# A change to a kernel

A Trainium2 kernel in raw Bass. Each change is traced through the code before it is run; then its result is given, and at the end why.

## The inputs

From the reference program:

~~~python
D_MODEL = 1024
BATCH = 1
SEQ = 1024
DEPTH = 1
CHUNK = 64
Q_BLOCK = 128
A_HEADS = 8
A_HEAD_DIM = 64
B_Q_HEADS = 16
B_KV_HEADS = 2
B_GROUP = B_Q_HEADS // B_KV_HEADS
B_HEAD_DIM = 64
WINDOW = 128
WINDOW_CHUNKS = WINDOW // CHUNK
NUM_BUCKETS = 32
MAX_DISTANCE = 128
TOTAL_HEADS = A_HEADS + B_Q_HEADS
D_FF = 4 * D_MODEL
DEEPNORM_ALPHA = (2 * DEPTH) ** 0.25
DEEPNORM_BETA = (8 * DEPTH) ** -0.25
LN_EPS = 1e-5
NEG_INF = -1e30
A_QK_WIDTH = A_HEADS * 2 * A_HEAD_DIM
A_V_WIDTH = A_HEADS * 2 * A_HEAD_DIM
B_Q_WIDTH = B_Q_HEADS * B_HEAD_DIM
B_KV_WIDTH = B_KV_HEADS * B_HEAD_DIM
IN_WIDTH = 2 * A_QK_WIDTH + A_V_WIDTH + B_Q_WIDTH + 2 * B_KV_WIDTH + 2 * D_MODEL
kernel_name = 'hybrid_diffattn_swa_sink_gated_deepnorm'
_drawn_inputs = setup_inputs
def setup_inputs(seed: int = 0) -> dict:
    key = jax.random.key(seed)
    ks = jax.random.split(key, 24)
    nrm = jax.random.normal
    f_in = D_MODEL ** -0.5
    col_scale = jnp.concatenate([
        jnp.ones((2 * A_QK_WIDTH,)), jnp.full((A_V_WIDTH,), DEEPNORM_BETA),
        jnp.ones((B_Q_WIDTH + B_KV_WIDTH,)), jnp.full((B_KV_WIDTH,), DEEPNORM_BETA),
        jnp.ones((2 * D_MODEL,))]) * f_in
    return {
        'x': nrm(ks[0], (BATCH, SEQ, D_MODEL)),
        'ln_in_g': 1.0 + 0.02 * nrm(ks[1], (D_MODEL,)),
        'ln_in_b': 0.02 * nrm(ks[2], (D_MODEL,)),
        'rel_bias': 0.5 * nrm(ks[3], (NUM_BUCKETS, TOTAL_HEADS)),
        'w_in': nrm(ks[4], (DEPTH, D_MODEL, IN_WIDTH)) * col_scale,
        'lambda_q1': 0.1 * nrm(ks[5], (DEPTH, A_HEAD_DIM)),
        'lambda_k1': 0.1 * nrm(ks[6], (DEPTH, A_HEAD_DIM)),
        'lambda_q2': 0.1 * nrm(ks[7], (DEPTH, A_HEAD_DIM)),
        'lambda_k2': 0.1 * nrm(ks[8], (DEPTH, A_HEAD_DIM)),
        'subln_g': 1.0 + 0.02 * nrm(ks[9], (DEPTH, 2 * A_HEAD_DIM)),
        'sinks': 0.5 * nrm(ks[10], (DEPTH, B_Q_HEADS)),
        'w_branch_a': nrm(ks[11], (DEPTH, A_V_WIDTH, D_MODEL)) * (DEEPNORM_BETA * A_V_WIDTH ** -0.5),
        'w_branch_b': nrm(ks[12], (DEPTH, B_Q_WIDTH, D_MODEL)) * (DEEPNORM_BETA * B_Q_WIDTH ** -0.5),
        'w_out': nrm(ks[13], (DEPTH, D_MODEL, D_MODEL)) * (DEEPNORM_BETA * f_in),
        'ln1_g': 1.0 + 0.02 * nrm(ks[14], (DEPTH, D_MODEL)),
        'ln1_b': 0.02 * nrm(ks[15], (DEPTH, D_MODEL)),
        'w_ff1': nrm(ks[16], (DEPTH, D_MODEL, D_FF)) * (DEEPNORM_BETA * f_in),
        'w_ff2': nrm(ks[17], (DEPTH, D_FF, D_MODEL)) * (DEEPNORM_BETA * D_FF ** -0.5),
        'ln2_g': 1.0 + 0.02 * nrm(ks[18], (DEPTH, D_MODEL)),
        'ln2_b': 0.02 * nrm(ks[19], (DEPTH, D_MODEL)),
    }
def setup_inputs(seed=0):
    import zlib
    import numpy as np
    out = dict(_drawn_inputs(seed))
    spreads = {}
    factors = {'lambda_q1': 200.0,
     'lambda_k1': 5.041,
     'lambda_q2': 7.362,
     'lambda_k2': 8.0,
     'subln_g': 26.971,
     'sinks': 200.0,
     'w_branch_b': 14.882,
     'ln1_g': 7.881,
     'ln1_b': 7.885,
     'ln2_g': 24.738,
     'ln2_b': 24.024}
    for name, (base, spread) in spreads.items():
        noise = np.random.default_rng([zlib.crc32(name.encode()), seed]).standard_normal(out[name].shape)
        drawn = base * np.exp(spread * noise) if base else spread * noise
        out[name] = __import__('jax').numpy.asarray(drawn.astype(out[name].dtype))
    for name, factor in factors.items():
        out[name] = (out[name] * factor).astype(out[name].dtype)
    return out
~~~

## The kernel

This version passes the check below. Parts that the changes do not touch are left out, as marked.

~~~python
import math
from contextlib import ExitStack
import numpy as np
import concourse.bass as bass
from concourse import mybir
F32 = mybir.dt.float32
F32R = mybir.dt.float32r
ALU = mybir.AluOpType
ACT = mybir.ActivationFunctionType
P = 128
SEQ = 1024
DM = 1024
KT = DM // P
NT = SEQ // P
HALF = 512
CHUNK = 64
HD = 64
A_HEADS = 8
B_HEADS = 16
B_PAIRS = B_HEADS // 2
BUCKETS = 32
D_FF = 4 * DM
FF_STEPS = D_FF // (2 * P)
ALPHA = 2.0 ** 0.25
EPS = 1e-5
MASKED = -1e30
LAMBDA_INIT = 0.2
SCALE = HD ** -0.5
LINE = 384
NEAR = 255
Q_A, K_A, V_A, Q_B, K_B, V_B, G_A, G_B = 0, 1024, 2048, 3072, 4096, 4224, 4352, 5376
TILES = ([(k, h) for h in range(A_HEADS) for k in ("qa", "ka", "va")]
         + [("kb", 0), ("vb", 0)] + [("qb", j) for j in range(B_PAIRS)]
         + [(kind, c) for kind in ("gb", "mb", "ga", "ma") for c in range(KT)]
         + [("ff", n) for n in range(2 * FF_STEPS)])
TILE = {t: n for n, t in enumerate(TILES)}
FF0 = TILE[("ff", 0)]
FREED_BY_ACT = ("va", "vb", "ga", "gb")
def freed(kind_by_act, group):
    return sum((TILES[g // 2][0] in FREED_BY_ACT) == kind_by_act for g in range(group + 1))
def count_of(kinds, group):
    return sum(TILES[g // 2][0] in kinds for g in range(group + 1))
MLP_FREED = freed(False, 2 * FF0 - 1)
BATCHES = []
for _t in range(NT):
# ... lines 46 to 58 left out
BATCH = {b: n for n, b in enumerate(BATCHES)}
SCORES = [("a", h, i, m, c) for h in range(A_HEADS) for i in range(NT) for c in range(1 + i // 4) for m in range(2)]
SCORES += [("b", j, s, m, 0) for j in range(B_PAIRS) for s in range(NT // 2) for m in range(2)]
SCORE = {s: n for n, s in enumerate(SCORES)}
HALVES = [2, 1, 1, 1, 1, 2, 2, 2]
def program(nc, x, ln_in_g, ln_in_b, rel_bias, w_in, lambda_q1, lambda_k1, lambda_q2, lambda_k2, subln_g, sinks,
            w_branch_a, w_branch_b, w_out, ln1_g, ln1_b, w_ff1, w_ff2, ln2_g, ln2_b, bucket_onehot, identity, out):
    h_spill = nc.dram_tensor("h_spill", (SEQ, DM), F32, kind="Internal").ap()
    o_spill = nc.dram_tensor("o_spill", (SEQ, DM), F32, kind="Internal").ap()
    mix_spill = nc.dram_tensor("mix_spill", (KT, P, SEQ), F32, kind="Internal").ap()
    bias_line = nc.dram_tensor("bias_line", (A_HEADS + B_HEADS, LINE), F32, kind="Internal").ap()
    bias_rows = nc.dram_tensor("bias_rows", (A_HEADS + B_HEADS, P, LINE), F32, kind="Internal").ap()
    with ExitStack() as ctx:
        def sb(name, shape, dt=F32):
            return ctx.enter_context(nc.sbuf_tensor(name, shape, dt))
        def sem(name):
            return ctx.enter_context(nc.semaphore(name))
# ... lines 76 to 78 left out
        hT = [sb("hT_hi", [P, KT, SEQ], F32R), sb("hT_lo", [P, KT, SEQ], F32R)]
        res = sb("res", [P, NT, DM])
        mix = sb("mix", [P, 4, SEQ])
# ... lines 82 to 100 left out
        ln_in = [mix[:, 0, :], mix[:, 1, :]]
# ... lines 102 to 105 left out
        ln_late = [o_buf[:, :], bias_b_buf[:, :]]
# ... lines 107 to 123 left out
        neg_mean = small[:, 248:252]
# ... lines 125 to 128 left out
        banks = [ctx.enter_context(nc.psum_tensor(f"bank{i}", [P, HALF], F32)) for i in range(8)]
        GEMM, SC, TR, PV = banks[0:2], banks[2:5], banks[5:7], banks[7]
        RING = [banks[2], banks[3], banks[4], banks[7]]
# ... lines 132 to 138 left out
        gemm_done = sem("gemm_done")
# ... lines 140 to 159 left out
        std_done = sem("std_done")
        var_ready = sem("var_ready")
        ln_centred = sem("ln_centred")
        ln_gain = sem("ln_gain")
        ln_done = sem("ln_done")
# ... lines 165 to 177 left out
        merged_lo = sem("merged_lo")
        res_loaded = [sem(f"res_loaded{t}") for t in range(NT)]
        wo_loaded = [sem(f"wo_loaded{t}") for t in range(KT)]
        wo_hi = sem("wo_hi")
        wo_lo = [sem("wo_lo_pool"), sem("wo_lo_dve")]
        late_loaded = sem("late_loaded")
        ring_done = sem("ring_done")
        ring_read = sem("ring_read")
        w2_loaded = sem("w2_loaded")
# ... lines 187 to 194 left out
        dve_chain = sem("dve_chain")
        stored = sem("stored")
        y_norm = sem("y_norm")
        sq_done = sem("sq_done")
        mean_ready = sem("mean_ready")
        block = ctx.enter_context(nc.Block())
        def w_source(kind, n):
            cols = {"qa": Q_A, "ka": K_A, "va": V_A, "kb": K_B, "vb": V_B, "ga": G_A, "gb": G_B}
            if kind == "qb":
                src = w_in[0].rearrange("(t p) c -> p t c", p=P)
                return [(w_raw[:, :, g * HD:(g + 1) * HD],
                         src[:, :, Q_B + (n + 8 * g) * HD:Q_B + (n + 8 * g + 1) * HD]) for g in range(2)]
            if kind == "mb":
                return [(w_raw[g * HD:(g + 1) * HD, :, :],
                         w_branch_b[0, g * HALF:(g + 1) * HALF, n * P:(n + 1) * P].rearrange("(t p) c -> p t c", p=HD))
                        for g in range(2)]
            if kind in cols:
                src = w_in[0, :, cols[kind] + n * P:cols[kind] + (n + 1) * P]
            elif kind == "ma":
                src = w_branch_a[0, :, n * P:(n + 1) * P]
            else:
                src = w_ff1[0, :, n * P:(n + 1) * P]
            src = src.rearrange("(t p) c -> p t c", p=P)
            return [(w_raw[:, g * 4:g * 4 + 4, :], src[:, g * 4:g * 4 + 4, :]) for g in range(2)]
        def row(a):
            a = a if len(a.shape) == 1 else a[0]
            return a.partition_broadcast(P)
# ... lines 222 to 256 left out
        def _(sp):
            def load_weights(n):
                if n >= 1:
                    sp.wait_ge(w_lo_done, n)
                for dst, src in w_source(*TILES[n]):
                    sp.dma_start(dst, src).then_inc(raw_loaded, 16)
            def constants(signal, *pairs):
                for dst, src in pairs:
                    sp.dma_start(dst, src).then_inc(signal, 16)
# ... lines 266 to 283 left out
            def skewed(head, first, n):
                return bass.AP(bias_rows.tensor, head * P * LINE + NEAR + first, [[LINE - 1, P], [1, n]])
            def load_bias_a(h):
                if h >= 2:
                    sp.wait_ge(scores_read, SCORE[("a", h - 1, 0, 0, 0)])
                sp.dma_start(bias_a[:, h % 2, SEQ - 2 * P:SEQ], skewed(h, -P, 2 * P)).then_inc(bias_loaded[h % 2], 16)
            def load_bias_b(j):
                if j >= 2:
                    sp.wait_ge(scores_read, SCORE[("b", j - 1, 0, 0, 0)])
                for m in range(2):
                    sp.dma_start(bias_b[:, j % 2, m, :], skewed(A_HEADS + j + 8 * m, -CHUNK, 192)).then_inc(bias_b_loaded[j % 2], 16)
            for n in range(2, FF0):
                kind, i = TILES[n]
                load_weights(n)
                if n == 2:
                    sp.wait_ge(rows_dram[0], 16)
                    load_bias_a(0)
                    for t in range(NT):
                        sp.wait_ge(ln_done, t + 1)
                        sp.dma_start(h_spill[t * P:(t + 1) * P, :], res[:, t, :]).then_inc(spilled, 16)
                if kind == "qa" and i >= 1:
                    load_bias_a(i)
# ... lines 306 to 312 left out
                if n >= 3 and TILES[n - 3][0] == "mb":
                    c = TILES[n - 3][1]
                    sp.wait_ge(freed_dve, freed(False, 2 * (n - 3) + 1))
                    sp.dma_start(mix_spill[c], mix[:, c % 4, :]).then_inc(mix_stored[c % 4], 16)
                    if c == 0:
                        for slot in range(4):
                            sp.wait_ge(o_stored[slot], 16 * A_HEADS * NT // 4)
                    sp.dma_start(res[:, c, :], o_spill[c * P:(c + 1) * P, :]).then_inc(o_loaded[c], 16)
                if kind == "ga" and i >= 4:
                    sp.wait_ge(mix_stored[i - 4], 32)
                    sp.dma_start(mix[:, i - 4, :], mix_spill[i - 4]).then_inc(mix_loaded[i - 4], 16)
                if n >= 3 and TILES[n - 3][0] == "ma" and TILES[n - 3][1] < 4:
                    c = TILES[n - 3][1]
                    sp.wait_ge(mixed, 2 * (c + 1))
                    sp.dma_start(mix[:, c, :], mix_spill[c + 4]).then_inc(mix_loaded[c], 16)
                if kind == "ma" and i == KT - 1:
                    load_weights(n + 1)
                    for t in range(NT):
                        sp.wait_ge(merged_lo, 2 * (t + 1))
                        sp.dma_start(res[:, t, :], h_spill[t * P:(t + 1) * P, :]).then_inc(res_loaded[t], 16)
                        if t < 4:
                            sp.wait_ge(mixed, 2 * (t + 5))
                        else:
                            sp.wait_ge(wo_lo[t % 2], (t - 4) // 2 + 1)
                        sp.dma_start(mix[:, t % 4, :], w_out[0, t * P:(t + 1) * P, :]).then_inc(wo_loaded[t], 16)
                    for part in wo_lo:
                        sp.wait_ge(part, KT // 2)
                    sp.dma_start(ln_late[0], row(ln1_g)).then_inc(late_loaded, 16)
                    sp.dma_start(ln_late[1], row(ln1_b)).then_inc(late_loaded, 16)
            ff1 = w_ff1[0].rearrange("(t p) c -> p t c", p=P)
            ff2 = w_ff2[0].rearrange("(n p) c -> p n c", p=P)
            def load_step(s, tiles=2):
                row_tile, col = s * 2, [s * (2 * P) + (n + 1) * P for n in range(tiles)]
                if not isinstance(s, int):
                    row_tile, col = sp.snap(row_tile), [sp.snap(c) for c in col]
                if not isinstance(s, int) or s:
                    sp.wait_ge(w2_lo, s)
                sp.dma_start(w2_raw, ff2[:, bass.ds(row_tile, 2), :]).then_inc(w2_loaded, 16)
                for n in range(tiles):
                    sp.wait_ge(w_lo_done, s * 2 + (FF0 + n + 1))
                    for g in range(2):
                        sp.dma_start(w_raw[:, g * 4:g * 4 + 4, :], ff1[:, g * 4:g * 4 + 4, bass.ds(col[n], P)]).then_inc(raw_loaded, 16)
            load_step(0)
            sp.wait_ge(ln_done, 2 * NT)
            sp.dma_start(ln_late[0], row(ln2_g)).then_inc(late_loaded, 16)
            sp.dma_start(ln_late[1], row(ln2_b)).then_inc(late_loaded, 16)
# ... lines 359 to 370 left out
        def _(pe):
            def three(bank, lhs, rhs, start, stop):
                pe.matmul(bank, lhs[0], rhs[0], start=start, stop=False)
                pe.matmul(bank, lhs[0], rhs[1], start=False, stop=False)
                return pe.matmul(bank, lhs[1], rhs[0], start=False, stop=stop)
            def group(n, half, kts=range(KT)):
                g = 2 * n + half
                if kts[0] == 0:
                    pe.wait_ge(w_lo_done, n + 1)
                    if g >= 2:
                        act = TILES[(g - 2) // 2][0] in FREED_BY_ACT
                        pe.wait_ge(freed_act if act else freed_dve, freed(act, g - 2))
                right = y if TILES[n][0] in ("ma", "mb") else hT
                for t in kts:
                    mm = three(GEMM[g % 2][:, :], [a[:, n % 2, t, :] for a in w],
                               [a[:, t, half * HALF:(half + 1) * HALF] for a in right], t == 0, t == KT - 1)
                if kts[-1] == KT - 1:
                    mm.then_inc(gemm_done, 1)
            def transposes(batch):
                n = BATCH[batch]
                if n >= 2:
                    pe.wait_ge(tr_lo, n - 1)
                for at, src in probs_tiles(batch):
                    mm = pe.transpose(TR[n % 2][:, at * P:(at + 1) * P], src, ident[:, :])
                mm.then_inc(tr_done, 1)
            def scores(kind, h, i, c, pieces):
                units = [SCORE[(kind, h, i, m, c)] for m in range(2)]
                if units[1] >= 3:
                    pe.wait_ge(scores_read, units[1] - 2)
                for queries, keys, at in pieces:
                    for left, right in ((0, 0), (0, 1), (1, 0)):
                        for m in range(2):
                            rows = slice(m * HD, (m + 1) * HD)
                            mm = pe.matmul(SC[units[m] % 3][:, at:at + keys.stop - keys.start], q[left][rows, h % 2, queries],
                                           k[right][rows, h % 2 if kind == "a" else 0, keys], start=not (left or right), stop=left == 1)
                            if left == 1 and at == pieces[-1][2]:
                                mm.then_inc(scores_done, 1)
# ... lines 408 to 423 left out
            def attend_a(h, i):
                n = h * NT + i
                pe.wait_ge(tr_lo, BATCH[("pa", h, i, i // 4)] + 1)
                if n:
                    pe.wait_ge(pv_read, n)
                for t in range(i + 1):
                    pe.matmul(PV[:, 0:2 * P], pT[0][:, t, :], v_a[:, t, :, :], start=t == 0, stop=False)
                    mm = pe.matmul(PV[:, 0:P], pT[1][:, t, :], v_a[:, t, 0, :], start=False, stop=t == i)
                mm.then_inc(pv_done, 1)
# ... lines 433 to 437 left out
                    def block_a(c):
                        scores("a", h, i, c, [(slice(i * P, (i + 1) * P), slice(c * HALF, min((c + 1) * HALF, (i + 1) * P)), 0)])
# ... lines 440 to 506 left out
                        if (kind, c) != ("b", 0):
                            group(TILE[("g" + kind, c)], half)
                pe.wait_ge(tr_lo, BATCH[("y" + kind, NT - 1, 1)] + 1)
                for c in range(KT):
                    for half in range(2):
                        group(TILE[("m" + kind, c)], half)
            ring = 0
            pe.wait_ge(merged_lo, 2 * KT)
            for t in range(NT + 1):
                if t < NT:
                    for half in range(2):
                        if ring >= 4:
                            pe.wait_ge(ring_read, ring - 3)
                        for n in range(KT):
                            if ring == 0:
                                pe.wait_ge(wo_lo[n % 2], n // 2 + 1)
                            mm = three(RING[ring % 4][:, :], [a[:, n, t * P:(t + 1) * P] for a in hT],
                                       [a[:, n, half * HALF:(half + 1) * HALF] for a in y], n == 0, n == KT - 1)
                        mm.then_inc(ring_done, 1)
                        ring += 1
                if t >= 2:
                    pe.wait_ge(ln_done, NT + t - 1)
                    for b in range(2):
                        transposes(("h1", t - 2, b))
            def hidden(s, n, half):
                pe.wait_ge(w_lo_done, s * 2 + (FF0 + n + 1))
                pe.wait_ge(freed_dve, s * 4 + (MLP_FREED + 2 * n + half - 1))
                for t in range(KT):
                    mm = three(GEMM[half][:, :], [a[:, n, t, :] for a in w],
                               [a[:, t, half * HALF:(half + 1) * HALF] for a in hT], t == 0, t == KT - 1)
                mm.then_inc(gemm_done, 1)
            def result(s, slot):
                pe.wait_ge(u_lo, s * 4)
                pe.wait_ge(w2_lo, s)
                for g in range(2 * NT):
                    t, half = g // 2, g % 2
                    pe.wait_ge(ring_read, s * 2 * NT + (g - 3))
                    for n in range(2):
                        mm = three(RING[g % 4][:, :], [a[:, slot, n, t * P:(t + 1) * P] for a in u],
                                   [a[:, slot, n, half * HALF:(half + 1) * HALF] for a in w2], n == 0, n == 1)
                    mm.then_inc(ring_done, 1)
            for n in range(2):
                for half in range(2):
# ... lines 550 to 556 left out
            def pe_step(s, slot):
                for n in range(2):
                    for half in range(2):
                        hidden(s, n, half)
                result(s, 1 - slot)
# ... lines 562 to 567 left out
        def _(act):
            splits = [0]
            def split_weights(upto):
                while splits[0] <= min(upto, len(TILES) - 1):
                    n = splits[0]
                    act.wait_ge(raw_loaded, 32 * (n + 1))
                    if n >= 2:
                        act.wait_ge(gemm_done, 2 * (n - 1))
                    act.activation(w[0][:, n % 2], w_raw[:, :, :], ACT.Copy).then_inc(w_hi_done, 1)
                    splits[0] += 1
            def batch_hi(batch, scale=1.0):
                act.wait_ge(tr_done, BATCH[batch] + 1)
                for dst, src in batch_views(batch, 0):
                    ins = act.activation(dst, src, ACT.Copy, scale=scale)
                ins.then_inc(tr_hi, 1)
            def group_hi(n, half):
                kind, h = TILES[n]
                g = 2 * n + half
                act.wait_ge(gemm_done, g + 1)
                cols = slice(half * HALF, (half + 1) * HALF)
                src = GEMM[g % 2][:, :]
                if kind in ("qa", "qb"):
                    act.activation(q[0][:, h % 2, cols], src, ACT.Copy, scale=SCALE).then_inc(qk_hi, 1)
                elif kind in ("ka", "kb"):
                    act.activation(k[0][:, h % 2, cols], src, ACT.Copy).then_inc(qk_hi, 1)
                elif kind in ("va", "vb"):
                    act.activation(vT[:, cols], src, ACT.Copy).then_inc(freed_act, 1)
                else:
                    act.activation(res[:, h, cols], src, ACT.Sigmoid).then_inc(freed_act, 1)
            def root(n, t):
                act.wait_ge(var_ready, n + 1)
                act.activation(std[:, n % 4:n % 4 + 1], mean_var[:, 2 * (n % 4) + 1:2 * (n % 4) + 2], ACT.Sqrt, bias=eps).then_inc(std_done, 1)
                act.activation(res[:, t, :], res[:, t, :], ACT.Identity, bias=neg_mean[:, n % 4:n % 4 + 1]).then_inc(ln_centred, 1)
            def centre_last(t):
                n = 2 * NT + t
                act.wait_ge(mean_ready, t + 1)
                act.activation(res[:, t, :], res[:, t, :], ACT.Identity, bias=neg_mean[:, n % 4:n % 4 + 1]).then_inc(ln_centred, 1)
                act.wait_ge(ln_centred, n + 1)
                act.activation(mix[:, 2, :], res[:, t, :], ACT.Square, accum_out=mean_var[:, 2 * (n % 4) + 1:2 * (n % 4) + 2]).then_inc(sq_done, 1)
                act.wait_ge(sq_done, A_HEADS * NT + t + 1)
                act.activation(std[:, n % 4:n % 4 + 1], mean_var[:, 2 * (n % 4) + 1:2 * (n % 4) + 2], ACT.Sqrt, bias=eps, scale=1.0 / DM).then_inc(std_done, 1)
            act.wait_ge(eps_ready, 1)
            for t in range(NT):
                root(t, t)
                if t == 0:
                    act.wait_ge(line_done, 1)
                    act.activation(line_sb, GEMM[0][0:A_HEADS + B_HEADS, 0:LINE], ACT.Copy).then_inc(line_sb_done, 1)
                if t in (5, 7):
                    split_weights(t // 6)
# ... lines 617 to 629 left out
            def store_rows(n):
                h, i = n // NT, n % NT
                act.wait_ge(o_scaled, n + 1)
                act.dma_start(o_spill[i * P:(i + 1) * P, h * P:(h + 1) * P], o_rows[:, n % 4, :]).then_inc(o_stored[n % 4], 16)
            def out_rows(n, h, i):
                act.wait_ge(pv_read, n + 1)
                act.wait_ge(inv_ready, n + 1)
                if n >= 4:
                    act.wait_ge(o_stored[n % 4], 16 * (n // 4))
                act.activation(o_rows[:, n % 4, :], o_sum[:, n % 2, 0:P], ACT.Copy, scale=inv[:, i % 2, 0:1]).then_inc(o_scaled, 1)
                if n >= 1:
                    act.wait_ge(sq_done, n)
                act.activation(unused[:, :], o_sum[:, n % 2, 0:P], ACT.Square, scale=inv[:, i % 2, 0:1],
                               accum_out=sq_sum[:, i, h:h + 1]).then_inc(sq_done, 1)
                if n >= 1:
                    store_rows(n - 1)
            def prev_a(h, i, steps=NT):
                return (h, i - 1) if i else (h - 1, steps - 1)
# ... lines 648 to 693 left out
                    if s == 0:
                        split_weights(TILE[("qb", j)] + 2)
                    if j + 1 < B_PAIRS and s % 2:
                        group_hi(TILE[("qb", j + 1)], s // 2)
            for b in range(2):
                batch_hi(("pb", B_PAIRS - 1, NT // 2 - 1, b))
            act.wait_ge(sq_done, A_HEADS * NT)
            act.activation(sq_sum[:, :, :], sq_sum[:, :, :], ACT.Sqrt, bias=eps, scale=1.0 / P).then_inc(y_norm, 1)
            for kind in ("b", "a"):
                for c in range(KT):
                    for b in range(2):
                        batch_hi(("y" + kind, c, b), sub_g if kind == "a" else 1.0)
                    split_weights(TILE[("g" + kind, c)] + 1)
                    act.wait_ge(tr_lo, BATCH[("y" + kind, c, 1)] + 1)
                    for half in range(2):
                        group_hi(TILE[("g" + kind, c)], half)
                for c in range(KT):
                    split_weights(TILE[("m" + kind, c)] + 1)
                    if kind == "a":
                        for half in range(2):
                            act.wait_ge(mixed, 2 * c + half + 1)
                            cols = slice(half * HALF, (half + 1) * HALF)
                            act.activation(hT[0][:, c, cols], res[:, c, cols], ACT.Copy).then_inc(merged_hi, 1)
            act.wait_ge(gemm_done, 2 * TILE[("ma", KT - 1)] + 2)
            for n in range(KT):
                act.wait_ge(wo_loaded[n], 16)
                act.activation(y[0][:, n, :], mix[:, n % 4, :], ACT.Copy).then_inc(wo_hi, 1)
            for t in range(NT):
                root(NT + t, t)
                if t >= 1:
                    for b in range(2):
                        batch_hi(("h1", t - 1, b))
            for b in range(2):
                batch_hi(("h1", NT - 1, b))
            def act_step(s, slot, split=(0, 1)):
                act.wait_ge(ring_done, max(s, 1) * 2 * NT if isinstance(s, int) else s * 2 * NT)
                act.wait_ge(w2_loaded, s * 16 + 16)
                act.activation(w2[0][:, slot], w2_raw, ACT.Copy).then_inc(w2_hi, 1)
                for n in range(2):
                    if n in split:
                        act.wait_ge(gemm_done, s * 4 + 2 * (FF0 + n))
                        act.wait_ge(raw_loaded, s * 64 + 32 * (FF0 + n + 2))
                        act.activation(w[0][:, 1 - n], w_raw[:, :, :], ACT.Copy).then_inc(w_hi_done, 1)
                    for half in range(2):
                        act.wait_ge(u_full_done, s * 4 + (2 * n + half + 1))
# ... lines 739 to 750 left out
        def _(pool):
            splits = [0]
            def split_weights(upto):
                while splits[0] <= min(upto, len(TILES) - 1):
                    n = splits[0]
                    pool.wait_ge(w_hi_done, n + 1)
                    pool.tensor_tensor(w[1][:, n % 2], w_raw[:, :, :], w[0][:, n % 2].bitcast(F32), ALU.subtract).then_inc(w_lo_done, 1)
                    splits[0] += 1
            def gain(n, g, t):
                pool.wait_ge(ln_centred if n < 2 * NT else std_done, n + 1)
                pool.tensor_tensor(res[:, t, :], res[:, t, :], g, ALU.mult).then_inc(ln_gain, 1)
            def bias_a_rest(h):
                slot = h % 2
                pool.wait_ge(bias_loaded[slot], 16 * (h // 2 + 1))
                pool.tensor_copy(bias_a[:, slot, 0:SEQ - 2 * P], bias_a[:, slot, SEQ - 2 * P:SEQ - 2 * P + 1].broadcast_to([P, SEQ - 2 * P])).then_inc(bias_ready, 1)
            pool.memset(eps, EPS).then_inc(eps_ready, 1)
            pool.wait_ge(ln_in_loaded, 32)
            for t in range(NT):
                gain(t, ln_in[0], t)
                if t == 5:
                    split_weights(0)
            split_weights(1)
            for n in range(2, TILE[("gb", 1)] + 1):
                split_weights(n)
                kind, i = TILES[n]
# ... lines 776 to 778 left out
                if n == TILE[("qb", 1)]:
                    pool.wait_ge(probs_ready, A_HEADS * NT)
                    pool.wait_ge(tr_done, BATCH[("pa", A_HEADS - 1, NT - 1, 1)] + 1)
                    pool.memset(s_b[:, :, :, :, 0:CHUNK], 0.0).then_inc(sb_zero, 1)
                if j >= 0:
                    for s in range(NT // 2):
                        o = j * NT // 2 + s
                        pool.wait_ge(pv_read, A_HEADS * NT + o + 1)
                        pool.wait_ge(inv_ready, A_HEADS * NT + o + 1)
                        pool.tensor_tensor(res[:, 2 * s:2 * s + 2, j * P:(j + 1) * P].rearrange("p b (m e) -> p b m e", m=2),
                                           o_sum[:, o % 2, :].rearrange("p (b m e) -> p b m e", b=2, m=2),
                                           inv4[:, o % 2, :].rearrange("p (b m) -> p b m", b=2).unsqueeze(3).broadcast_to([P, 2, 2, HD]),
                                           ALU.mult).then_inc(o_scaled, 1)
            for n in range(TILE[("gb", 2)], TILE[("ff", 0)] + 1):
                split_weights(n)
            for n in range(0, KT, 2):
                pool.wait_ge(wo_hi, n + 1)
                pool.tensor_tensor(y[1][:, n, :], mix[:, n % 4, :], y[0][:, n, :].bitcast(F32), ALU.subtract).then_inc(wo_lo[0], 1)
            pool.wait_ge(late_loaded, 32)
            for t in range(NT):
                gain(NT + t, ln_late[0], t)
            def pool_step(s, slot, split=(0, 1)):
                pool.wait_ge(w2_hi, s + 1)
                pool.tensor_tensor(w2[1][:, slot], w2_raw, w2[0][:, slot].bitcast(F32), ALU.subtract).then_inc(w2_lo, 1)
                for n in range(2):
                    if n in split:
                        pool.wait_ge(w_hi_done, s * 2 + (FF0 + n + 2))
                        pool.tensor_tensor(w[1][:, 1 - n], w_raw[:, :, :], w[0][:, 1 - n].bitcast(F32), ALU.subtract).then_inc(w_lo_done, 1)
                    for half in range(2):
                        pool.wait_ge(u_hi, s * 4 + (2 * n + half + 1))
                        cols = slice(half * HALF, (half + 1) * HALF)
                        pool.tensor_tensor(u[1][:, slot, n, cols], u_full[:, n, cols], u[0][:, slot, n, cols].bitcast(F32),
                                           ALU.subtract).then_inc(u_lo, 1)
            pool_step(0, 0)
            pool_step(1, 1)
            with pool.Fori(1, FF_STEPS // 2 - 1) as pair:
                for slot in range(2):
                    pool_step(pair * 2 + slot, slot)
            pool_step(FF_STEPS - 2, 0)
            pool_step(FF_STEPS - 1, 1, split=(0,))
            pool.wait_ge(late_loaded, 64)
            for t in range(NT):
                gain(2 * NT + t, ln_late[0], t)
        @block.vector
        def _(dve):
            ticks = [0]
            def link(ins):
                ticks[0] += 1
                ins.then_inc(dve_chain, 1)
                dve.wait_ge(dve_chain, ticks[0])
            def batch_lo(batch, scale=None):
                dve.wait_ge(tr_hi, BATCH[batch] + 1)
                for (dst, src), (hi, _) in zip(batch_views(batch, 1), batch_views(batch, 0)):
                    if scale is None:
                        ins = dve.tensor_tensor(dst, src, hi.bitcast(F32), ALU.subtract)
                    else:
                        ins = dve.scalar_tensor_tensor(dst, src, scale, hi.bitcast(F32), ALU.mult, ALU.subtract)
                ins.then_inc(tr_lo, 1)
            def qk_lo(n, half):
                kind, h = TILES[n]
                g = 2 * n + half
                dve.wait_ge(qk_hi, count_of(("qa", "ka", "kb", "qb"), g))
                cols = slice(half * HALF, (half + 1) * HALF)
                src = GEMM[g % 2][:, :]
                dst = q if kind in ("qa", "qb") else k
                hi = dst[0][:, h % 2, cols].bitcast(F32)
                dve.scalar_tensor_tensor(dst[1][:, h % 2, cols], src, SCALE if dst is q else 1.0, hi, ALU.mult, ALU.subtract).then_inc(freed_dve, 1)
            def moments(n, t):
                s = n % 4
                for half in range(2):
                    ins = dve.bn_stats(stats[:, 6 * half:6 * half + 6], res[:, t, half * HALF:(half + 1) * HALF])
                link(ins)
                link(dve.bn_aggr(mean_var[:, 2 * s:2 * s + 2], stats))
                dve.tensor_scalar(neg_mean[:, s:s + 1], mean_var[:, 2 * s:2 * s + 1], -1.0, None, ALU.mult).then_inc(var_ready, 1)
            def norm(n, t, shift):
                s = n % 4
                dve.wait_ge(std_done, n + 1)
                link(dve.reciprocal(rstd[:, s:s + 1], std[:, s:s + 1]))
                dve.wait_ge(ln_gain, n + 1)
                dve.scalar_tensor_tensor(res[:, t, :], res[:, t, :], rstd[:, s:s + 1], shift, ALU.mult, ALU.add).then_inc(ln_done, 1)
            for t in range(NT + 2):
                if t < NT:
                    dve.wait_ge(x_loaded[t], 16)
# ... lines 862 to 992 left out
            def gated(kind, c, half, dst):
                g = 2 * TILE[(kind, c)] + half
                cols = slice(half * HALF, (half + 1) * HALF)
                dve.wait_ge(gemm_done, g + 1)
                dve.tensor_tensor(dst[:, c % 4 if dst is mix else c, cols], GEMM[g % 2][:, :], res[:, c, cols], ALU.mult).then_inc(freed_dve, 1)
            def merged_low(n):
                c, cols = n // 2, slice(n % 2 * HALF, (n % 2 + 1) * HALF)
                dve.wait_ge(merged_hi, n + 1)
                dve.tensor_tensor(hT[1][:, c, cols], res[:, c, cols], hT[0][:, c, cols].bitcast(F32), ALU.subtract).then_inc(merged_lo, 1)
            def over_norms(c):
                dve.wait_ge(o_loaded[c], 16)
                for h in range(A_HEADS):
                    z = res[:, c, h * P:(h + 1) * P]
                    ins = dve.tensor_scalar(z, z, sq_sum[:, c, h:h + 1], None, ALU.mult)
                ins.then_inc(y_rows, 1)
# ... lines 1008 to 1026 left out
            for b in range(2):
                batch_lo(("ya", KT - 1, b), sub_g)
            dve.wait_ge(freed_act, freed(True, 2 * TILE[("ga", KT - 1)] + 1))
            for c in range(KT):
                for half in range(2):
                    cols = slice(half * HALF, (half + 1) * HALF)
                    if half == 0:
                        dve.wait_ge(mix_loaded[c % 4], 16 * (c // 4 + 1))
                    gated("ma", c, half, res)
                    dve.wait_ge(freed_dve, freed(False, 2 * TILE[("ma", c)] + half))
                    dve.tensor_tensor(res[:, c, cols], res[:, c, cols], mix[:, c % 4, cols], ALU.add).then_inc(mixed, 1)
                    if c or half:
                        merged_low(2 * c + half - 1)
            merged_low(2 * KT - 1)
            for n in range(1, KT, 2):
                dve.wait_ge(wo_hi, n + 1)
                dve.tensor_tensor(y[1][:, n, :], mix[:, n % 4, :], y[0][:, n, :].bitcast(F32), ALU.subtract).then_inc(wo_lo[1], 1)
            ring = 0
            for t in range(NT):
                dve.wait_ge(res_loaded[t], 16)
                for half in range(2):
                    cols = slice(half * HALF, (half + 1) * HALF)
                    dve.wait_ge(ring_done, ring + 1)
                    dve.scalar_tensor_tensor(res[:, t, cols], res[:, t, cols], ALPHA, RING[ring % 4][:, :], ALU.mult, ALU.add).then_inc(ring_read, 1)
                    ring += 1
                dve.wait_ge(ring_read, ring)
                moments(NT + t, t)
                if t == 1:
                    dve.wait_ge(late_loaded, 32)
                if t >= 1:
                    norm(NT + t - 1, t - 1, ln_late[1])
# ... lines 1058 to 1064 left out
            def square(s, n, half):
                cols = slice(half * HALF, (half + 1) * HALF)
                k = 2 * n + half
                dve.wait_ge(gemm_done, s * 4 + (2 * FF0 + k + 1))
                if not isinstance(s, int) or s:
                    dve.wait_ge(u_lo, s * 4 + (k - 3))
                dve.tensor_scalar(u_full[:, n, cols], GEMM[half][:, :], 0.0, None, ALU.max).then_inc(freed_dve, 1)
                dve.wait_ge(freed_dve, s * 4 + (MLP_FREED + k + 1))
                dve.tensor_tensor(u_full[:, n, cols], u_full[:, n, cols], u_full[:, n, cols], ALU.mult).then_inc(u_full_done, 1)
            def dve_step(s):
                for n in range(2):
                    for half in range(2):
                        square(s, n, half)
                for g in range(2 * NT):
                    t, cols = g // 2, slice(g % 2 * HALF, (g % 2 + 1) * HALF)
                    dve.wait_ge(ring_done, s * 2 * NT + (g + 1))
                    if isinstance(s, int) and s == 1:
                        ins = dve.scalar_tensor_tensor(res[:, t, cols], res[:, t, cols], ALPHA, RING[g % 4][:, :], ALU.mult, ALU.add)
                    else:
                        ins = dve.tensor_tensor(res[:, t, cols], res[:, t, cols], RING[g % 4][:, :], ALU.add)
                    ins.then_inc(ring_read, 1)
# ... lines 1086 to 1106 left out
_INS = ['x', 'ln_in_g', 'ln_in_b', 'rel_bias', 'w_in', 'lambda_q1', 'lambda_k1', 'lambda_q2', 'lambda_k2', 'subln_g',
        'sinks', 'w_branch_a', 'w_branch_b', 'w_out', 'ln1_g', 'ln1_b', 'w_ff1', 'w_ff2', 'ln2_g', 'ln2_b']
def bucket_table():
    rel = np.arange(LINE) - NEAR
    half, exact = BUCKETS // 2, BUCKETS // 4
    n = np.abs(rel)
    far = np.log(np.maximum(n, 1).astype(np.float32) / np.float32(exact)) / np.float32(math.log(128 / exact))
    far = np.minimum(exact + (far * np.float32(half - exact)).astype(np.int32), half - 1)
    bucket = np.where(rel > 0, half, 0) + np.where(n < exact, n, far)
    return (np.arange(BUCKETS)[:, None] == bucket[None, :]).astype(np.float32)
def kernel(**inputs):
# ... lines 1118 to 1124 left out
    for name in _INS + list(constants):
        a = _np.ascontiguousarray(inputs[name] if name in inputs else constants[name])
        arrays[f"in_{name}_dram"] = a
        args.append(nc.dram_tensor(f"in_{name}_dram", a.shape, _mybir.dt.from_np(a.dtype), kind="ExternalInput").ap())
    args.append(nc.dram_tensor("out_0_dram", (1, SEQ, DM), _mybir.dt.float32, kind="ExternalOutput").ap())
# ... lines 1130 to 1133 left out
~~~

## The check

Each version is built for the chip and then run in the instruction-level simulator with its race detector on. The run must end, and the outputs must be finite and agree with the reference within bounds. A version can fail by a data race, a semaphore race, a deadlock, NaN or inf, wrong values, a read of memory that it has not written, or a refusal by the build. The simulator fills memory that was never written with NaN and refuses most reads of bytes that still belong to an earlier tile.

## Change 1, to the kernel above

~~~diff
--- before.py
+++ after.py
@@ -36,6 +36,7 @@
 TILE = {t: n for n, t in enumerate(TILES)}
 FF0 = TILE[("ff", 0)]
 FREED_BY_ACT = ("va", "vb", "ga", "gb")
+WO_POOL = (2, 4, 6)
 def freed(kind_by_act, group):
     return sum((TILES[g // 2][0] in FREED_BY_ACT) == kind_by_act for g in range(group + 1))
 def count_of(kinds, group):
@@ -198,6 +199,9 @@
         sq_done = sem("sq_done")
         mean_ready = sem("mean_ready")
         block = ctx.enter_context(nc.Block())
+        def wo_split(n):
+            by_pool = n in WO_POOL
+            return wo_lo[0 if by_pool else 1], sum((m in WO_POOL) == by_pool for m in range(n + 1))
         def w_source(kind, n):
             cols = {"qa": Q_A, "ka": K_A, "va": V_A, "kb": K_B, "vb": V_B, "ga": G_A, "gb": G_B}
             if kind == "qb":
@@ -287,6 +291,9 @@
                 if h >= 2:
                     sp.wait_ge(scores_read, SCORE[("a", h - 1, 0, 0, 0)])
                 sp.dma_start(bias_a[:, h % 2, SEQ - 2 * P:SEQ], skewed(h, -P, 2 * P)).then_inc(bias_loaded[h % 2], 16)
+            def load_residual(t):
+                sp.wait_ge(merged_lo, 2 * (t + 1))
+                sp.dma_start(res[:, t, :], h_spill[t * P:(t + 1) * P, :]).then_inc(res_loaded[t], 16)
             def load_bias_b(j):
                 if j >= 2:
                     sp.wait_ge(scores_read, SCORE[("b", j - 1, 0, 0, 0)])
@@ -328,15 +335,15 @@
                 if kind == "ma" and i == KT - 1:
                     load_weights(n + 1)
                     for t in range(NT):
-                        sp.wait_ge(merged_lo, 2 * (t + 1))
-                        sp.dma_start(res[:, t, :], h_spill[t * P:(t + 1) * P, :]).then_inc(res_loaded[t], 16)
                         if t < 4:
                             sp.wait_ge(mixed, 2 * (t + 5))
                         else:
-                            sp.wait_ge(wo_lo[t % 2], (t - 4) // 2 + 1)
+                            sp.wait_ge(*wo_split(t - 4))
                         sp.dma_start(mix[:, t % 4, :], w_out[0, t * P:(t + 1) * P, :]).then_inc(wo_loaded[t], 16)
-                    for part in wo_lo:
-                        sp.wait_ge(part, KT // 2)
+                        if t == 3:
+                            load_residual(0)
+                    for t in range(1, NT):
+                        load_residual(t)
                     sp.dma_start(ln_late[0], row(ln1_g)).then_inc(late_loaded, 16)
                     sp.dma_start(ln_late[1], row(ln1_b)).then_inc(late_loaded, 16)
             ff1 = w_ff1[0].rearrange("(t p) c -> p t c", p=P)
@@ -510,24 +517,28 @@
                 for c in range(KT):
                     for half in range(2):
                         group(TILE[("m" + kind, c)], half)
-            ring = 0
-            pe.wait_ge(merged_lo, 2 * KT)
-            for t in range(NT + 1):
+            for n in range(KT):
+                pe.wait_ge(merged_lo, 2 * n + 2)
+                pe.wait_ge(*wo_split(n))
+                for g in range(4):
+                    t, half = g // 2, g % 2
+                    mm = three(RING[g][:, :], [a[:, n, t * P:(t + 1) * P] for a in hT],
+                               [a[:, n, half * HALF:(half + 1) * HALF] for a in y], n == 0, n == KT - 1)
+                    if n == KT - 1:
+                        mm.then_inc(ring_done, 1)
+            ring = 4
+            for t in range(2, NT + 1):
                 if t < NT:
                     for half in range(2):
-                        if ring >= 4:
-                            pe.wait_ge(ring_read, ring - 3)
+                        pe.wait_ge(ring_read, ring - 3)
                         for n in range(KT):
-                            if ring == 0:
-                                pe.wait_ge(wo_lo[n % 2], n // 2 + 1)
                             mm = three(RING[ring % 4][:, :], [a[:, n, t * P:(t + 1) * P] for a in hT],
                                        [a[:, n, half * HALF:(half + 1) * HALF] for a in y], n == 0, n == KT - 1)
                         mm.then_inc(ring_done, 1)
                         ring += 1
-                if t >= 2:
-                    pe.wait_ge(ln_done, NT + t - 1)
-                    for b in range(2):
-                        transposes(("h1", t - 2, b))
+                pe.wait_ge(ln_done, NT + t - 1)
+                for b in range(2):
+                    transposes(("h1", t - 2, b))
             def hidden(s, n, half):
                 pe.wait_ge(w_lo_done, s * 2 + (FF0 + n + 1))
                 pe.wait_ge(freed_dve, s * 4 + (MLP_FREED + 2 * n + half - 1))
@@ -594,15 +605,17 @@
                     act.activation(vT[:, cols], src, ACT.Copy).then_inc(freed_act, 1)
                 else:
                     act.activation(res[:, h, cols], src, ACT.Sigmoid).then_inc(freed_act, 1)
-            def root(n, t):
+            def deviation(n):
                 act.wait_ge(var_ready, n + 1)
                 act.activation(std[:, n % 4:n % 4 + 1], mean_var[:, 2 * (n % 4) + 1:2 * (n % 4) + 2], ACT.Sqrt, bias=eps).then_inc(std_done, 1)
+            def root(n, t):
+                deviation(n)
                 act.activation(res[:, t, :], res[:, t, :], ACT.Identity, bias=neg_mean[:, n % 4:n % 4 + 1]).then_inc(ln_centred, 1)
             def centre_last(t):
                 n = 2 * NT + t
                 act.wait_ge(mean_ready, t + 1)
                 act.activation(res[:, t, :], res[:, t, :], ACT.Identity, bias=neg_mean[:, n % 4:n % 4 + 1]).then_inc(ln_centred, 1)
-                act.wait_ge(ln_centred, n + 1)
+                act.wait_ge(ln_centred, NT + t + 1)
                 act.activation(mix[:, 2, :], res[:, t, :], ACT.Square, accum_out=mean_var[:, 2 * (n % 4) + 1:2 * (n % 4) + 2]).then_inc(sq_done, 1)
                 act.wait_ge(sq_done, A_HEADS * NT + t + 1)
                 act.activation(std[:, n % 4:n % 4 + 1], mean_var[:, 2 * (n % 4) + 1:2 * (n % 4) + 2], ACT.Sqrt, bias=eps, scale=1.0 / DM).then_inc(std_done, 1)
@@ -697,6 +710,9 @@
                         group_hi(TILE[("qb", j + 1)], s // 2)
             for b in range(2):
                 batch_hi(("pb", B_PAIRS - 1, NT // 2 - 1, b))
+            def out_hi(n):
+                act.wait_ge(wo_loaded[n], 16)
+                act.activation(y[0][:, n, :], mix[:, n % 4, :], ACT.Copy).then_inc(wo_hi, 1)
             act.wait_ge(sq_done, A_HEADS * NT)
             act.activation(sq_sum[:, :, :], sq_sum[:, :, :], ACT.Sqrt, bias=eps, scale=1.0 / P).then_inc(y_norm, 1)
             for kind in ("b", "a"):
@@ -711,15 +727,16 @@
                     split_weights(TILE[("m" + kind, c)] + 1)
                     if kind == "a":
                         for half in range(2):
+                            if c == KT - 1 and half:
+                                act.wait_ge(gemm_done, 2 * TILE[("ma", KT - 1)] + 2)
+                                out_hi(0)
                             act.wait_ge(mixed, 2 * c + half + 1)
                             cols = slice(half * HALF, (half + 1) * HALF)
                             act.activation(hT[0][:, c, cols], res[:, c, cols], ACT.Copy).then_inc(merged_hi, 1)
-            act.wait_ge(gemm_done, 2 * TILE[("ma", KT - 1)] + 2)
-            for n in range(KT):
-                act.wait_ge(wo_loaded[n], 16)
-                act.activation(y[0][:, n, :], mix[:, n % 4, :], ACT.Copy).then_inc(wo_hi, 1)
+            for n in range(1, KT):
+                out_hi(n)
             for t in range(NT):
-                root(NT + t, t)
+                deviation(NT + t)
                 if t >= 1:
                     for b in range(2):
                         batch_hi(("h1", t - 1, b))
@@ -756,8 +773,7 @@
                     pool.wait_ge(w_hi_done, n + 1)
                     pool.tensor_tensor(w[1][:, n % 2], w_raw[:, :, :], w[0][:, n % 2].bitcast(F32), ALU.subtract).then_inc(w_lo_done, 1)
                     splits[0] += 1
-            def gain(n, g, t):
-                pool.wait_ge(ln_centred if n < 2 * NT else std_done, n + 1)
+            def gain(g, t):
                 pool.tensor_tensor(res[:, t, :], res[:, t, :], g, ALU.mult).then_inc(ln_gain, 1)
             def bias_a_rest(h):
                 slot = h % 2
@@ -766,7 +782,8 @@
             pool.memset(eps, EPS).then_inc(eps_ready, 1)
             pool.wait_ge(ln_in_loaded, 32)
             for t in range(NT):
-                gain(t, ln_in[0], t)
+                pool.wait_ge(ln_centred, t + 1)
+                gain(ln_in[0], t)
                 if t == 5:
                     split_weights(0)
             split_weights(1)
@@ -791,12 +808,9 @@
                                            ALU.mult).then_inc(o_scaled, 1)
             for n in range(TILE[("gb", 2)], TILE[("ff", 0)] + 1):
                 split_weights(n)
-            for n in range(0, KT, 2):
+            for n in WO_POOL:
                 pool.wait_ge(wo_hi, n + 1)
                 pool.tensor_tensor(y[1][:, n, :], mix[:, n % 4, :], y[0][:, n, :].bitcast(F32), ALU.subtract).then_inc(wo_lo[0], 1)
-            pool.wait_ge(late_loaded, 32)
-            for t in range(NT):
-                gain(NT + t, ln_late[0], t)
             def pool_step(s, slot, split=(0, 1)):
                 pool.wait_ge(w2_hi, s + 1)
                 pool.tensor_tensor(w2[1][:, slot], w2_raw, w2[0][:, slot].bitcast(F32), ALU.subtract).then_inc(w2_lo, 1)
@@ -818,7 +832,8 @@
             pool_step(FF_STEPS - 1, 1, split=(0,))
             pool.wait_ge(late_loaded, 64)
             for t in range(NT):
-                gain(2 * NT + t, ln_late[0], t)
+                pool.wait_ge(std_done, 2 * NT + t + 1)
+                gain(ln_late[0], t)
         @block.vector
         def _(dve):
             ticks = [0]
@@ -852,6 +867,9 @@
                 dve.tensor_scalar(neg_mean[:, s:s + 1], mean_var[:, 2 * s:2 * s + 1], -1.0, None, ALU.mult).then_inc(var_ready, 1)
             def norm(n, t, shift):
                 s = n % 4
+                if NT <= n < 2 * NT:
+                    dve.wait_ge(var_ready, n + 1)
+                    dve.scalar_tensor_tensor(res[:, t, :], res[:, t, :], neg_mean[:, s:s + 1], ln_late[0], ALU.add, ALU.mult).then_inc(ln_gain, 1)
                 dve.wait_ge(std_done, n + 1)
                 link(dve.reciprocal(rstd[:, s:s + 1], std[:, s:s + 1]))
                 dve.wait_ge(ln_gain, n + 1)
@@ -1037,10 +1055,12 @@
                     dve.tensor_tensor(res[:, c, cols], res[:, c, cols], mix[:, c % 4, cols], ALU.add).then_inc(mixed, 1)
                     if c or half:
                         merged_low(2 * c + half - 1)
-            merged_low(2 * KT - 1)
-            for n in range(1, KT, 2):
-                dve.wait_ge(wo_hi, n + 1)
-                dve.tensor_tensor(y[1][:, n, :], mix[:, n % 4, :], y[0][:, n, :].bitcast(F32), ALU.subtract).then_inc(wo_lo[1], 1)
+            for n in range(KT):
+                if n not in WO_POOL:
+                    dve.wait_ge(wo_hi, n + 1)
+                    dve.tensor_tensor(y[1][:, n, :], mix[:, n % 4, :], y[0][:, n, :].bitcast(F32), ALU.subtract).then_inc(wo_lo[1], 1)
+                if n == 0:
+                    merged_low(2 * KT - 1)
             ring = 0
             for t in range(NT):
                 dve.wait_ge(res_loaded[t], 16)
~~~

### Trace

**Step 1. The hunks.**
- `WO_POOL = (2, 4, 6)` and `wo_split(n)`: the semaphore and count that show the low part of w_out tile n is done.
- SP: `load_residual(t)` collects the `merged_lo` wait and the `res` load. The w_out loads into `mix[:, t % 4, :]` now wait on `wo_split(t - 4)`. Residual 0 is loaded after w_out tile 3, and residuals 1..7 after tile 7. The closing `for part in wo_lo: sp.wait_ge(part, KT // 2)` is removed.
- PE: the first four output groups (RING 0..3) run tile by tile over n, each with its own waits; the rest start at ring 4.
- ACT: `deviation` is split from `root`; LN1 drops its centring. The count in `centre_last` becomes `NT + t + 1`. `out_hi(0)` moves before the last merged half.
- Pool: `gain` loses its wait, which its callers now make. The low parts are n = 2, 4, 6, and the LN1 gain is gone.
- DVE: `norm` adds a fused `(res + neg_mean) * ln_late[0]`. The low parts are n = 0, 1, 3, 5, 7, and `merged_low(15)` comes after n = 0.

**Step 2. Counts of `wo_split`.** n = 0 gives (wo_lo[1], 1); 1 gives (wo_lo[1], 2); 2 gives (wo_lo[0], 1); 3 gives (wo_lo[1], 3); 4 gives (wo_lo[0], 2); 5 gives (wo_lo[1], 4); 6 gives (wo_lo[0], 3); 7 gives (wo_lo[1], 5). DVE increments wo_lo[1] five times and Pool increments wo_lo[0] three times, each in ascending n. The counts match.

**Step 3. Can the moved `out_hi(0)` deadlock?** It needs `wo_loaded[0]`, which needs `mixed >= 10`, reached at c = 4. It also needs gemm_done for the last "ma" group. That group needs freed_dve from two groups earlier. DVE at c = 7, half 1 runs `gated`, then `mixed` 16, then `merged_low(14)`, which needs `merged_hi >= 15`. ACT gave increment 15 at c = 7, half 0, before `out_hi(0)`. DVE then waits `wo_hi >= 1`, which `out_hi(0)` supplies, and `merged_low(15)` needs merged_hi 16, which ACT issues next. SP's `load_weights(n + 1)` needs tile ma7 split, done at c = 6. There is no cycle. `y[0][:, 0, :]` is overwritten only after every "ma" matmul finished.

**Step 4. PE.** Tile n waits `merged_lo >= 2n + 2`, so both halves of hT tile n are complete, and waits for its own w_out low part, which follows the high part. For n = 0 the values are 2 and wo_lo[1] >= 1; for n = 7 they are 16 and wo_lo[1] >= 5. Four accumulations are open at once, but in four different banks, so a start flag, which per the Trainium skill's PSUM page clears bits only in its own bank, harms no other. ring_done still rises 1..4 in order. Ring 4 waits ring_read >= 1, and ring 15 waits 12. Each of these closes.

**Step 5. LN1 on DVE.** The new instruction reads res and ln_late[0] from SBUF with a `[P, 1]` scalar, all starting at partition 0. `late_loaded >= 32` is waited at t == 1, before the first norm. `var_ready >= n + 1` covers neg_mean. The final res write waits `ln_gain >= n + 1`: 8 increments come from Pool in the first norm, then 9..16 from DVE, then 17..24 from Pool. The algebra (x - mean)·g·rstd + b is unchanged. ln_centred now totals 8 before the last norm, so `NT + t + 1` gives 9..16, matching `centre_last`. Nothing breaks in the printed lines.

**Step 6. SP reuse of mix by the w_out loads.** Tile 4 goes to slot 0 after wo_lo[1] >= 1, which follows wo_hi 1, so both readers of tile 0 are done. Tile 5 follows wo_lo[1] >= 2, tile 6 follows wo_lo[0] >= 1, and tile 7 follows wo_lo[1] >= 3. `res[:, 0, :]` is replaced after merged_lo >= 2, and row 7 after 16. These are ordered.

**Step 7. What did the removed wait protect?** It required both wo_lo at 4, meaning that all eight tiles had been read out of mix. After it SP issued the two ln_late loads and then `load_step(0)`, whose first DMA is `sp.dma_start(w2_raw, ...)`. With s = 0 the `w2_lo` wait is skipped. The remaining SP waits before it are wo_lo[1] >= 3, wo_lo[0] >= 1 and merged_lo >= 16. None covers tiles 4..7. DVE gives merged_lo 16 right after low part 0. So the w2_raw DMA can be issued while tiles 4..7 are still landing or being read.

**Step 8. Where is w2_raw?** Its declaration is left out, so space has to decide. Per partition: hT 65536, res 32768, mix 16384, y (two of KT × SEQ × 4) 65536, w 16384, w_raw 4096, and the two ln_late rows 8192. All are live around the output projection, since y and hT feed it, res takes the residual, w holds ff tiles and w_raw is being filled. The sum is 208896 bytes. The Trainium skill's SBUF page gives about 208 KiB usable, leaving about 4,000 bytes for ident, small and stats. w2_raw holds 2 × 1024 × 4 = 8192 bytes and cannot be separate. Its DMA has no ring_done wait, so y is not a sound home, and u and w2 (32768 each) fill y's 65536 bytes later. w2_raw and u_full are 8192 each, exactly mix's 16384. `centre_last` also uses `mix[:, 2, :]` as scratch once these are dead. So w2_raw is two slots of mix.

**Step 9. Following the failure.** If the slots are 0 and 1, the DMA overwrites w_out tiles 4 and 5; if 2 and 3, tiles 6 and 7. The tile loads (`wo_loaded[4..7]`) are awaited by ACT, never by SP. ACT's `out_hi(4)` and onward, and the subtractions on Pool and DVE, read those slots with nothing ordering SP's write behind them. Both DMAs come from SP, but the DMA page says same-queue DMAs are not ordered in completion; only a semaphore wait orders them. SP reaches w2_raw after issuing only eight more residual and row loads since tile 7, with merged_lo already near 16. The write-after-write and write-after-read are both unordered. Any home in y would race as well, against PE reading y.

**Step 10. The ln_late loads themselves.** o_buf and bias_b_buf belong to the attention phase; wo_lo[0] >= 1 places Pool past it and the DVE waits place DVE past it. The exact aliasing is unseen, but this looks clean.

**Step 11. Weighing.** Counts, progress and arithmetic hold. The removed wait leaves the w2_raw load unordered with the last w_out tiles in mix. That placement is inferred from the byte total rather than read from a declaration. Wrong values could follow, but the race detector should report the unordered access first. The forecast is a data race.

Verdict before the run: it fails with a data race (chance of passing: 10 in 100).

### Result

The version failed with a data race.

~~~text
RaceCondition: Single-core race (core 0)
WRITE(mix) without proper synchronization with prior op READ(mix) which is Pool instruction #124, but this WRITE is only synchronized with Pool instructions through #123. The current op is SDMA packets on HWDGE queue of SP (qSPDynamicHW) engines 0,1,2,3,4,5,6,7,8,9,10,11,12,13,14,15 (#231 on engine 0).
Prior Instruction I-11323 :  PL TensorTensor wait:S[wo_hi]>=5 out=[dt.float32r@y_lo_set+4096:[[8192, 128], [1, 1024]]] in=[dt.float32@mix_set:[[4096, 128], [1, 1024]], dt.float32@y_hi_set+4096:[[8192, 128], [1, 1024]]] op=AluOpType.subtract  update:S[wo_lo_pool]++1
Current Instruction I-412 :  SP DMACopy out=[dt.float32@mix_set:[[4096, 128], [1024, 2], [1, 1024]]] in=[dt.float32@in_w_ff2_dram_set:[[1024, 128], [131072, 2], [1, 1024]]] queue=qSPDynamicHW mode=Copy oob_is_err=True cce_op=AluOpType.bypass single_packet=False ant_dge_precooked=True  update:S[w2_loaded]+=16
~~~

## Why change 1 failed

Another version passed the same check. Against the failing version:

~~~diff
--- before.py
+++ after.py
@@ -344,6 +344,8 @@
                             load_residual(0)
                     for t in range(1, NT):
                         load_residual(t)
+                    for n in (KT - 2, KT - 1):
+                        sp.wait_ge(*wo_split(n))
                     sp.dma_start(ln_late[0], row(ln1_g)).then_inc(late_loaded, 16)
                     sp.dma_start(ln_late[1], row(ln1_b)).then_inc(late_loaded, 16)
             ff1 = w_ff1[0].rearrange("(t p) c -> p t c", p=P)
~~~

The message names the first load of `load_step(0)`, `sp.dma_start(w2_raw, ff2[...])`. It writes `mix` from element 0 in a `[1024, 2]` block, so `w2_raw` covers slots 0 and 1. The read is Pool's subtraction for n = 4: it waits `wo_hi` >= 5, reads `mix` slot 0 and writes the low `y` at 4096 = 4 × 1024.

SP's strongest waits before that load are `wo_lo[0]` >= 1, `wo_lo[1]` >= 3 and `merged_lo` >= 16. The first covers Pool's n = 2 only, which is #123; n = 4 is #124. The removed `sp.wait_ge(part, KT // 2)` had required four increments on each semaphore, which covered all eight tiles. With s = 0, `load_step` skips its `w2_lo` wait.

The repair waits `wo_split(6)` = (`wo_lo[0]`, 3) and `wo_split(7)` = (`wo_lo[1]`, 5). Each low part follows its high part, so every reader of `mix` is finished. That is a cure.

The rule, that a DMA issued by SP may overwrite bytes that compute engines read only after a semaphore shows those readers done, rests on the code and the message. A chip could be harmed (not run): nothing holds the load back. The DMA page adds that one queue does not order completions, so the load can also mix with w_out tiles 4 and 5.

The trace in hindsight. The forecast was right. Steps 7 and 8 decided it: the dropped `wo_lo` waits, then `w2_raw` placed in two slots of `mix`. That placement was an inference from a byte total, since the declaration is left out; 208896 bytes recounts correctly, and the message confirms slots 0 and 1, so the slots 2 and 3 case falls away.

Step 9 is false in "only eight more residual and row loads since tile 7": it is seven residual loads (1..7) and two rows, nine.

Step 10's aliasing of `ln_late` rested on left-out lines; the passing repair raised no objection there in the simulator.

To carry over. When a closing wait on a DMA queue is removed or split into per-tile waits, recount what the remaining waits cover for every later load on that queue, including one under another name that shares the buffer's bytes.
